# A change to a kernel

A Trainium2 kernel in raw Bass. Each change is traced through the code before it is run; then its result is given, and at the end why.

## The inputs

From the reference program:

~~~python
D_MODEL = 1024
BATCH = 1
SEQ = 512
DEPTH = 1
CHUNK = 64
N_PREV_CHUNKS = 8
BAND = (N_PREV_CHUNKS + 1) * CHUNK
HEAD_DIM = 64
H_A = 8
H_B = 4
V_DIM_B = 2 * HEAD_DIM
W_A = H_A * HEAD_DIM
QK_B = H_B * 2 * HEAD_DIM
W_B = H_B * V_DIM_B
REL_CLIP = 128
N_REL = 2 * REL_CLIP + 1
ROT_DIM = HEAD_DIM // 4
ROPE_THETA = 500000.0
D_FF = 4 * D_MODEL
Q_BLOCK = 128
LN_EPS = 1e-5
RMS_EPS = 1e-5
NEG_INF = -1e30
DEEPNORM_ALPHA = (2.0 * DEPTH) ** 0.25
DEEPNORM_BETA = (8.0 * DEPTH) ** -0.25
N_GATES = 2
IN_COLS = 3 * W_A + 2 * QK_B + W_B + N_GATES * D_MODEL
GDN_HEADS = 4
GDN_HEAD_DIM = 128
GDN_WIDTH = GDN_HEADS * GDN_HEAD_DIM
GDN_CONV = 4
GDN_CHUNK = 64
DIL_HEADS = 8
DIL_HEAD_DIM = 64
DIL_WIDTH = DIL_HEADS * DIL_HEAD_DIM
DIL_PATTERNS = ((128, 1), (512, 4), (2048, 16))
BAND_BLOCK = 128
MIX_WIDTH = GDN_WIDTH + DIL_WIDTH
IN_COLS_2 = 3 * GDN_WIDTH + GDN_WIDTH + 2 * GDN_HEADS + 3 * DIL_WIDTH
D_FF_2 = 2816
FFN_CONV = 3
EPS = 1e-6
_drawn_inputs = setup_inputs
def setup_inputs(seed=0):
    out = dict(first_inputs(seed))
    for name, value in second_inputs(seed + 1).items():
        if name != "x":
            out[name + "_2"] = value
    return out
def setup_inputs(seed=0):
    import zlib
    import numpy as np
    out = dict(_drawn_inputs(seed))
    spreads = {}
    factors = {'b_gate': 5.35,
     'rel_bias': 2.824,
     'lambda_q1': 64.0,
     'lambda_q2': 3.346,
     'lambda_k2': 5.142,
     'subln_g': 3.553,
     'norm1_w_2': 3.73,
     'gdn_norm_w_2': 6.157,
     'norm2_w_2': 10.81,
     'final_norm_w_2': 8.017}
    for name, (base, spread) in spreads.items():
        noise = np.random.default_rng([zlib.crc32(name.encode()), seed]).standard_normal(out[name].shape)
        drawn = base * np.exp(spread * noise) if base else spread * noise
        out[name] = __import__('jax').numpy.asarray(drawn.astype(out[name].dtype))
    for name, factor in factors.items():
        out[name] = (out[name] * factor).astype(out[name].dtype)
    return out
~~~

## The kernel

This version passes the check below. Parts that the changes do not touch are left out, as marked.

~~~python
import math
from contextlib import ExitStack
import numpy as np
import concourse.bass as bass
from concourse import mybir
F32 = mybir.dt.float32
F32R = mybir.dt.float32r
I32 = mybir.dt.int32
ALU = mybir.AluOpType
ACT = mybir.ActivationFunctionType
AX = mybir.AxisListType
S = 512
D = 1024
ALPHA = 2.0 ** 0.25
LAM_INIT = 0.8 - 0.6 * math.exp(-0.3 * 0)
NEG = -1e30
LOW = -3e38
PCOLS = {}
_at = 0
for _name, _n in (("b_gate", 16), ("ln1_g", 8), ("ln1_b", 8), ("ln2_g", 8), ("ln2_b", 8), ("n1", 8), ("n2", 8),
                  ("nf", 8), ("conv", 48), ("fconv", 132), ("subln", 1), ("gdn", 1)):
    PCOLS[_name] = _at
    _at += _n
NP = _at
NROW = 4 * 64 + 8
C_ID, C_PERM, C_MEAN, C_ONE, C_DIAG = range(5)
G_TRI, G_BLK, G_H0, G_H1, G_INC, G_ID, G_LEV = range(7)
N_G = G_LEV + 6
def shape_constants():
    p = np.arange(128)[:, None]
    f = np.arange(128)[None, :]
    c = np.zeros((128, 5, 128), np.float32)
    c[:, C_ID] = p == f
    for base in (0, 64):
        for m in range(8):
            c[base + m + 8, C_PERM, base + m] = -1.0
            c[base + m, C_PERM, base + m + 8] = 1.0
    c[:, C_MEAN] = 1.0 / D
    c[:, C_ONE] = 1.0
    c[:, C_DIAG] = np.where((f // 64) <= (p // 64), 0.0, NEG)
    g = np.zeros((128, N_G, 128), np.float32)
    same = (p // 64) == (f // 64)
    g[:, G_TRI] = same & (p <= f)
    g[:, G_BLK] = same
    g[:, G_H0] = p < 64
    g[:, G_H1] = p >= 64
    i, j = p % 64, np.arange(64)[None, :]
    g[:, G_INC, :64] = np.where(i <= j, 0.0, NEG)
    g[:, G_ID, :64] = i == j
    g[:, G_ID, 64:72] = (p % 32) == np.arange(8)[None, :]
    for n in range(6):
        s = 1 << n
        g[:, G_LEV + n, :64] = ((i // (2 * s)) == (j // (2 * s))) & ((i % (2 * s)) < s) & ((j % (2 * s)) >= s)
    strips = np.zeros((128, 2, 512), np.float32)
    j = np.arange(512)[None, :]
    strips[:, 0, 384:] = c[:, C_DIAG]
    dist = p + 384 - j
    mult = ((dist >= 0) & (dist <= 128)).astype(np.float64)
    mult += (dist >= 0) & (dist % 4 == 0)
    mult += (dist >= 0) & (dist % 16 == 0)
    strips[:, 1] = np.where(mult > 0, np.log(np.maximum(mult, 1)), NEG)
    d = np.arange(128) % 64
    inv = (np.float32(500000.0) ** (-np.arange(0, 16, 2, dtype=np.float32) / np.float32(16))).astype(np.float32)
    freq = np.where(d < 16, inv[d % 8], np.float32(0)).astype(np.float32)[:, None]
    return c.reshape(128, -1), g.reshape(128, -1), strips.reshape(128, -1), freq
PANELS = [("w_in", i) for u in range(4) for i in (u, 4 + u, 8 + u)]
PANELS += [("w_in", i) for u in range(4) for i in (12 + u, 16 + u, 20 + u)]
PANELS += [("w_in", 24 + i) for i in range(16)]
PANELS += [("w_ab", i) for i in range(8)]
PANELS += [("w_o", i) for i in range(8)]
def ff_order(total, group, ahead):
    seq, done, groups = [], 0, -(-total // group)
    for g in range(groups):
        want = min(total, group * (g + 1) + ahead)
        while done < want:
            seq.append(("up", done))
            done += 1
        seq.append(("down", g))
    return seq
# ... lines 80 to 83 left out
CONVS = (4, 5, 6, 7, 0, 1, 2, 3, 8, 9, 10, 11)
QKV_2 = [(u, j) for u in range(8, 12) for j in range(3)]
def qkv_2(u, j):
    return "w_in_2", 16 + 4 * j + u - 8
# ... lines 88 to 98 left out
NTH = {p: n for n, p in enumerate(PANELS)}
RAW = 4
HL = 4
BEGUN = 3
LOW_AT = 3
def steps_of(name):
    return {"w_down_end": 6}.get(name, 8)
def k_order(name):
    return (4, 5, 6, 7, 0, 1, 2, 3) if name == "w_o_2" else tuple(range(steps_of(name)))
STEPS_A, STEPS_B, STEPS_GATE = 1, 2, 2
STEPS_UNIT = (2, 1, 1, 2, 1, 1)
STEPS_DECAYS = (2, 3, 3)
STEPS_INVERSE = (6, 6)
STEPS_SCAN = (8, 8)
def order_of_work():
    work, side, later = [], [], []
    st = {"loads": 0, "splits": 0, "lows": 0, "taken": 0, "done": 0}
    def do(*item):
        work.append(item)
    def flush():
        while later:
            later.pop(0)()
    def run(gens, n):
        while n > 0 and gens:
            try:
                next(gens[0])
                n -= 1
            except StopIteration:
                gens.pop(0)
    def load_weights():
        do("load", st["loads"])
        st["loads"] += 1
    def ready_weights(upto):
        while st["splits"] < min(len(PANELS), upto) and st["splits"] - HL < st["done"]:
            while st["loads"] < min(len(PANELS), st["splits"] + RAW):
                load_weights()
            do("split", st["splits"])
            st["splits"] += 1
    def low_weights(upto=None):
        while st["lows"] < (st["splits"] if upto is None else min(upto, st["splits"])):
            do("low", st["lows"])
            st["lows"] += 1
    def take(name, i):
        n = st["taken"]
        assert PANELS[n] == (name, i), (PANELS[n], name, i)
        ready_weights(n + HL)
        if st["lows"] <= n:
            low_weights()
        st["taken"] += 1
        return n
    def project(name, i, steps=0, flush_at=3, then=None, between=()):
        n = take(name, i)
        many = steps_of(name)
        do("panel", n)
        for p, k in enumerate(k_order(name)):
            do("mm", n, k)
            if p == many - 1:
                st["done"] = n + 1
            if p == LOW_AT:
                low_weights()
            if p == flush_at:
                flush()
            for q, *item in between:
                if q == p:
                    do(*item)
            if p < many - 1:
                run(side, steps * (p + 1) // many - steps * p // many)
        if then is not None:
            do(*then)
        run(side, steps - steps * (many - 1) // many)
        return n
# ... lines 170 to 230 left out
    def unit_a(u):
        do("strip", u)
        yield from heads(u)
    def unit_b(u):
# ... lines 235 to 249 left out
        do("feat", u)
    def start(to, unit, u):
        do("vturn", u)
        to.append(unit(u))
    def rope_tables():
        do("angles")
        yield
        for table in ("cos", "sin"):
            do("turns", table)
            yield
            do("rest", table)
            yield
            do(table)
# ... lines 263 to 274 left out
            do("ring", "P", (0, 1))
            do("ring", "S", (3, 2))
        later.append(lambda u=u: start(side, unit_a, u))
    do("lambda")
    run(tables, 9)
    do("subln")
    for u in range(4, 8):
        n = project("w_in", 8 + u, STEPS_B)
        do("ropein", n)
        later.append(lambda n=n: do("rope", n))
        n = project("w_in", 12 + u, STEPS_B)
        do("ropein", n)
        later.append(lambda n=n: do("rope", n))
        n = project("w_in", 16 + u, STEPS_B)
        do("plain", n)
        later.append(lambda u=u: start(side, unit_b, u))
    do("halfgate")
    for i in range(16):
        n = project("w_in", 24 + i, STEPS_GATE)
        do("gate", n)
    run(side, 999)
    do("ring", "P", (1, 2, 4, 0))
# ... lines 297 to 303 left out
        for half in (range(4), range(4, 8)):
# ... lines 305 to 314 left out
    def residual(name, tag, sums):
        first = project_first([(name, i) for i in range(BEGUN)])
        for i in range(8):
            n = first[i] if i < BEGUN else project(name, i)
            do(tag, n)
            do("sum", sums, i)
# ... lines 321 to 354 left out
    for kind, i in FF1:
# ... lines 356 to 374 left out
    def conv_ends_at(j):
        return j if j < 5 else 2 * j - 5
# ... lines 377 to 439 left out
    def gdn_decays():
        for i in range(8):
            for kind, h in (("decay1", i), ("decay2", i - 1), ("lower", i - 2), ("level1", i - 4)):
                if 0 <= h < 4:
                    do(kind, h)
            if i in (5, 7):
                do("inv0", (5, 7).index(i))
            yield
# ... lines 448 to 472 left out
    def gdn_scan():
        for s in range(10):
            if s > 0:
                do("scan1", s)
                if s > 1:
                    do("sqg", s - 1)
                yield
            if s < 8:
                do("scan2", s)
                yield
    def last_units():
        yield from heads(10)
        yield from heads(11)
    def in_turn(live):
        while live:
            for g in list(live):
                try:
                    next(g)
                except StopIteration:
                    live.remove(g)
            yield
# ... lines 494 to 517 left out
    def taps3():
        m = started.pop(0)
        do("taps3", m)
        if m >= 22:
            later.append(lambda: do("gated2", m - 22))
    def conv3(m):
        do("conv3", m)
        if started:
            taps3()
        started.append(m)
    for kind, i in FF2:
# ... lines 529 to 560 left out
WORK = order_of_work()
RANK = {}
# ... lines 563 to 566 left out
def at(*item):
    return RANK[item]
SHARED = {
# ... lines 570 to 606 left out
}
VALUES = {}
for _shared, _kinds in SHARED.items():
    _count = 0
    for _item in WORK:
        for _name in _kinds.get(_item, _kinds.get(_item[0], ())):
            _count += 1
            VALUES[(_name, *_item)] = _shared, _count
RING_OF = {"panel": "P", "panelb": "P", "score": "S", "babank": "S", "baturn": "S", "vturn": "T", "turn": "T",
           "rope": "T", "feat": "T", "obank": "O", "vtok": "O", "means": "O", "lnrows": "O", "rmsrows": "O",
           "lnmean": "S", "lnstat": "X", "rmsstat": "X", "tokens2": "U", "turnk": "U", "turnq": "U", "decay1": "D", "kk": "S",
           "kq": "T", "inv0": "D", "inva": "I", "invb": "I", "solve": "I", "solvek": "I",
           "scan1": "C", "scan2": "C", "scano": "Q", "scan2odd": "Q", "gated": "T", "sums2": "S", "rowcopy": "X", "idle": "S"}
SECOND = {"decay2": ("kk", "kq"), "scan2": ("scan2odd",)}
PAIRED = ("inv0", "inva", "invb", "solve", "solvek")
def place_banks():
    rings, bank, before, holds = {"X": (5,), "Q": (7,), "U": (7,)}, {}, {}, {}
    turn = dict.fromkeys("PSTOXQUCDI", 0)
    def place(item):
        ring = RING_OF[item[0]]
        b = rings[ring][turn[ring] % len(rings[ring])]
        turn[ring] += 1
        bank[item] = b
        before[item] = holds.get(b)
        holds[b] = item
    for item in WORK:
# ... lines 633 to 653 left out
BANK, BEFORE = place_banks()
def unit_kind(u):
    return "heads" if u < 4 or u >= 8 else "maps"
def panel_of(u, j):
    return NTH["w_in", 4 * j + u] if u < 4 else NTH["w_in", 12 + 4 * j + u - 4] if u < 8 else NTH["w_in_2", 16 + 4 * j + u - 8]
HOMES = {u: (8 + u % 4, 12 + u % 4, 20 + u % 2, 16 + u % 4) for u in range(8)}
HOMES |= {8: (29, 30, 31, 28), 9: (36, 37, 31, 39), 10: (40, 41, 31, 42), 11: (43, 44, 31, 35)}
XF = 49
SCORES = [x for x in WORK if x[0] == "score"]
TURNS = [x for x in WORK if x[0] == "turn"]
SCORE_NO = {x: r for r, x in enumerate(SCORES)}
TURN_NO = {x: r for r, x in enumerate(TURNS)}
N_AB = 64
N_AB_TURNS = 48
def p_home(u, i):
    r = SCORE_NO["score", u, i]
    return (22 if u < 8 else XF if u < 10 else 24) + r % 4
def pt_home(u, i):
    r = TURN_NO["turn", u, i]
    return ((26, 27, 28, 48) if u < 8 else (XF + 4, XF + 5, XF + 6, XF + 7) if u < 10 else (32, 33, 34, XF + 10))[r % 4]
LEVELS = []
# ... lines 675 to 679 left out
def unit_of(n):
    return UNIT_OF[n]
UNIT_OF = {panel_of(u, j): (u, j) for u in range(12) for j in range(3)}
GATE_HOMES = (41, 42, 43, 44, 45, 46, 47, 32, 33, 34, 35, 20, 21, 37, 38, 39)
STRIP_B, COS, SIN, ANG, TURN = 36, 37, 38, 39, 40
JUNK = 31
SUM1, SUM2, SQ, SUM1_ALL = 22, 23, 24, 27
RELU, SQUARE = 28, 31
CG, WBA, R1 = 45, 44, 38
KTM, VTM, QTM, GK, GQ = 0, 4, 8, 12, 16
CU, CT, BAF = 20, 23, 28
DEC, EG, LT, AT, GT = 32, 8, 24, 20, 32
STATE, UU, STRIP_D = 8, 10, 48
Z, ZZ, JUNK_D = (29, 30, 36, 37), (28, 39), 46
X2 = 12
U3, C3, R2, R3 = 24, 27, 39, 40
HID = [(2 * j, 2 * j + 1) for j in range(8)] + [(32, 33)]
HID2 = [(16 + 2 * j, 17 + 2 * j) for j in range(9)]
SM = {}
_at = 0
for _name, _n in (("soft", 96), ("freq", 1), ("lam", 8), ("lt", 128), ("sub", 1), ("half", 16), ("warm", 1), ("ss", 32),
                  ("ln", 32), ("rms", 16), ("cw", 48), ("rn", 32), ("ba", 32), ("bet", 16), ("al", 16), ("e1", 16),
                  ("w1", 16), ("gg", 16), ("ngc", 16), ("gam", 16), ("kend", 16), ("gend", 32), ("ea", 4), ("tmp1", 16),
                  ("gs", 64), ("nf", 1), ("gains", 16)):
    SM[_name] = _at
    _at += _n
N_SM = _at
class Waits:
    def __init__(self, e):
        self.e, self.seen = e, {}
    def wait_ge(self, sem, value):
        if value > self.seen.get(sem.name, 0):
            self.e.wait_ge(sem, value)
            self.seen[sem.name] = value
class Signals(dict):
    def __init__(self, nc, ctx):
        super().__init__()
        self.nc, self.ctx = nc, ctx
    def __missing__(self, name):
        self[name] = self.ctx.enter_context(self.nc.semaphore(f"s_{name}"))
        return self[name]
def build(nc, a, out):
    ctx = ExitStack()
    with ctx:
        def sb(name, shape, dt=F32):
            return ctx.enter_context(nc.sbuf_tensor(name, shape, dt))
        Fm = sb("Fm", [128, 49, 512])
        Rm = sb("Rm", [128, 22, 512], F32R)
        with nc.sbuf_tensor("Xr", [128, 12, 512], F32R) as Xr:
            pass
        Xf = sb("Xf", [128, 12, 512])
        Wraw = sb("Wraw", [128, RAW, 1024])
        Whi = sb("Whi", [128, HL, 1024], F32R)
        Wlo = sb("Wlo", [128, HL, 1024], F32R)
        CC = sb("CC", [128, 5, 128])
        par = sb("par", [128, NP])
        rowp = sb("rowp", [128, NROW])
        sm = sb("sm", [128, N_SM])
        banks = [ctx.enter_context(nc.psum_tensor(f"bank{i}", [128, 512], F32)) for i in range(8)]
        SG = Signals(nc, ctx)
        def sig(name, *item):
            shared, value = VALUES[(name, *item)]
            return SG[shared], value
        ident, perm, mean_m, ones, diagm = (CC[:, i, :] for i in (C_ID, C_PERM, C_MEAN, C_ONE, C_DIAG))
        x2_dram = a["x2_scratch"]
        def F(i):
            return Fm[:, i, :] if i < XF else Xf[:, i - XF, :]
        def R(i):
            return Rm[:, i, :] if i < 22 else Xr[:, i - 22, :]
        def G(i):
            return Xf[:, i, :]
        def bank(*item):
            return banks[BANK[item]][:, :]
        def small(name, first=0, n=1):
            return sm[:, SM[name] + first:SM[name] + first + n]
        def col(name, i=0):
            return par[:, PCOLS[name] + i:PCOLS[name] + i + 1]
        def cg(n):
            return F(CG + n // 4)[:, 128 * (n % 4):128 * (n % 4) + 128]
        def by_tile(ap):
            return ap.rearrange("p (t f) -> p t f", t=4)
        def every_tile(ap, n=128):
            return ap.unsqueeze(1).broadcast_to([128, 4, n])
        def each_column(ap, n=128):
            return ap.unsqueeze(2).broadcast_to([128, 4, n])
        def tiles4():
            return [(i, slice(128 * i, 128 * i + 128)) for i in range(4)]
        def square(t):
            return slice(64 * t, 64 * t + 64)
        def half(r):
            return slice(64 * r, 64 * r + 64)
        def squares(p):
            return [(2 * p + m, t, m ^ r) for r in range(2) for t in range(4) for m in range(2)]
        def decay_mask(h):
            return G(8 + 3 * (h // 2))[:, 256 * (h % 2):256 * (h % 2) + 256]
        def inverse(h):
            return G(3 * h + 1)
        XT, XN = slice(0, 256), slice(256, 512)
        def chunks_at(s):
            return [(2 * p + m, s - m) for p in range(2) for m in range(2) if 0 <= s - m < 8]
        def pair(h):
            return slice(128 * (h // 2), 128 * (h // 2) + 128)
        def by_pair(ap):
            return ap.rearrange("p (q c) -> p q c", q=2)
        def scan_home(s):
            b = (s // 2) % 4
            return Fm[:, VTM + s % 2:VTM + s % 2 + 3:2, 128 * b:128 * b + 128]
        def rows_at(s):
            return half(0) if s == 0 else half(1) if s in (1, 8) else slice(0, 128)
        def scan_u(h, c):
            if c == 0:
                return F(VTM + h)[half(0), 0:128]
            return F(UU + (c + h % 2) % 2)[half(c % 2), pair(h)]
        def soft(u, name, i, n=1):
            c = 48 * (u % 2) + 8 * ("mx", "nm", "su", "rs", "cf").index(name) + i
            return small("soft", c, n)
        def gated_home(k):
            return 24 + 2 * k if k < 4 else 16 + 2 * (k - 4)
        def head_home(u):
            return 16 + 2 * u if u < 4 else gated_home(u - 4)
# ... lines 800 to 840 left out
        def low_part(n):
            return SG["w_lo"], at("low", n)
# ... lines 843 to 867 left out
        def let_go(item):
# ... lines 869 to 876 left out
                return [sig("baf", "baf")]
            if kind == "baturn":
                return [sig("ba", "baturn")]
            if kind == "sums2":
                return [sig("gs", "gates2", 4)]
            if kind == "vturn":
                return [(SG["vt"], at(*item))]
            if kind == "turn":
                return [(SG["pt"], at(*item))]
            if kind == "rope":
                return [(SG["ropesin"], at(*item))]
            if kind == "feat":
                return [(SG["feat_hi"], at(*item)), (SG["feat_lo"], at(*item))]
            if kind == "obank":
                return [(SG["head_hi"], at("headout", *i)), (SG["head_lo"], at("headout", *i))]
            if kind == "vtok":
                return [(SG["vnormed"], at(*item))]
            if kind == "means":
                return [(SG["centred"], at("centre", i[0], 7))]
            if kind == "lnrows":
# ... lines 897 to 940 left out
        def made(u, j):
            n = panel_of(u, j)
            if u >= 8:
                return SG["scaled"], at("scaled", u, j)
            if u >= 4 and j < 2:
                return SG["roped"], at("rope", n)
            return SG["plain"], at("plain", n)
        def p_freed(u, i):
            if unit_kind(u) == "heads":
                return SG["turned"], at("turn", u, i)
            if i % 2:
                return SG["mixed_p"], at("mix", u, i)
            return SG["turned"], at("turn", u, i + 1)
        def pt_freed(u, i):
            if unit_kind(u) == "heads":
                return SG["valued"], at("value", u, i // 2)
            return SG["vtoked"], at("vtok", u, i)
        def rope_home(n):
            u, j = unit_of(n)
            return HOMES[u][j]
        def affined(norm, j):
            if norm == 0 or j % 2:
                return SG["affine"], at("affine", norm, j)
            return SG["affine_v"], at("affinev", norm, j)
        def sum_src(tag, j):
            return F(j if tag < 3 else X2 + j)
        def summed(tag, j):
            if tag == 0:
                return SG["mixed"], at("mixed", NTH["w_o", j])
            if tag == 1:
                return SG["down"], at("down", NTH["w_ff2", 24 + j])
            if tag == 2:
                return affined(1, j)
            if tag == 3:
                return SG["mixed2"], at("mixed2", NTH["w_o_2", j])
            return SG["down2"], at("down2", NTH["w_down_end", j])
        def sq_rank(tag, j):
            return 7 * tag + j - 1
        def sq_freed(r):
            tag, j = r // 7, r % 7 + 1
            return (SG["sum2"], 6 * tag + j) if j < 7 else (SG["sum2_last"], tag + 1)
        def stat_used(tag):
            return sig("lnstat", "lnstat", tag - 1) if tag < 3 else sig("rmsstat", "rmsstat", tag - 1)
        def level_home(h, n):
            return (EG if n % 2 else DEC) + h
        def level_made(h, n):
            return SG["level"], LEVELS.index((h, n)) + 1
        def c3_freed(r):
            j = r // 2
            return (SG["hid2_lo"], at("gated2", j)) if r % 2 == 0 else (SG["hidden2"], at("gated2", j))
        def q_freed(w, u, j):
            if 4 <= u < 8 and j < 2:
                w.wait_ge(SG["scored"], at("score", u - 4, 7))
            if 2 <= u < 8 and j == 2:
                w.wait_ge(SG["vturned"], at("vturn", u - 2))
        def tensor_engine(e):
            w = Waits(e)
            def mm(o, l, r, first=True, last=True):
                return e.matmul(o, l, r, start=first, stop=last)
            def tr(o, x):
                return e.transpose(o, x, ident)
            def bank_free(*item):
                if BEFORE[item] is not None:
                    for s, v in let_go(BEFORE[item]):
                        w.wait_ge(s, v)
            for what, *i in WORK:
# ... lines 1007 to 1050 left out
                elif what == "vturn":
                    u, = i
                    w.wait_ge(*made(u, 2))
                    bank_free("vturn", u)
                    w.wait_ge(SG["consts"], 80)
                    b, v = bank("vturn", u), F(HOMES[u][2])
                    for _, s in tiles4():
                        m = tr(b[:, s], v[:, s])
                    m.then_inc(SG["vturned"], 1)
                elif what == "rope":
                    n, = i
                    w.wait_ge(SG["ropein"], at("ropein", n))
                    bank_free("rope", n)
                    w.wait_ge(SG["consts"], 80)
                    mm(bank("rope", n), perm, F(rope_home(n))).then_inc(SG["permuted"], 1)
                elif what == "score":
                    u, j = i
                    t, m = j // 2, j % 2
                    n = 128 * (t + 1)
                    w.wait_ge(*made(u, 0))
                    w.wait_ge(*made(u, 1))
                    bank_free("score", u, j)
                    mm(bank("score", u, j)[:, 0:n], F(HOMES[u][0])[64 * m:64 * m + 64, 128 * t:128 * t + 128],
                       F(HOMES[u][1])[64 * m:64 * m + 64, 0:n]).then_inc(SG["scored"], 1)
                elif what == "turn":
# ... lines 1076 to 1082 left out
                    bank_free("turn", u, j)
                    w.wait_ge(SG["consts"], 80)
                    b = bank("turn", u, j)
                    for k in range(j // 2 + 1):
# ... lines 1087 to 1094 left out
                    o, vv = bank("obank", u), by_tile(F(HOMES[u][3]))
# ... lines 1096 to 1106 left out
                    o, pt, vv = bank("vtok", u, j)[:, 0:128], F(pt_home(u, j)), by_tile(F(HOMES[u][3]))
# ... lines 1108 to 1110 left out
                elif what == "feat":
                    u, = i
                    w.wait_ge(SG["rmsed"], at("rmsb", u))
                    w.wait_ge(*sig("sub", "subln"))
                    bank_free("feat", u)
                    b, src = bank("feat", u), F(29 + u % 2)
# ... lines 1117 to 1119 left out
                elif what == "means":
# ... lines 1121 to 1124 left out
                    w.wait_ge(*summed(norm, 7))
                    mm(bank("means", norm), mean_m, sum_src(norm, 7), False, True).then_inc(SG["p_norm"], 1)
                elif what == "lnmean":
                    norm, = i
# ... lines 1129 to 1345 left out
        def scalar_engine(e):
            w = Waits(e)
            def act(o, x, func=ACT.Copy, **kw):
                return e.activation(o, x, func, **kw)
            def panel(n):
                w.wait_ge(SG["panel"], n + 1)
                return bank("panel", n)
            for what, *i in WORK:
# ... lines 1354 to 1364 left out
                elif what == "plain":
# ... lines 1366 to 1368 left out
                    q_freed(w, u, j)
                    act(F(HOMES[u][j]), b, scale=0.125 if j == 0 else 1.0).then_inc(SG["plain"], 1)
                elif what == "ropein":
                    n, = i
                    b = panel(n)
                    u, j = unit_of(n)
                    q_freed(w, u, j)
                    act(F(HOMES[u][j]), b, scale=0.125 if j == 0 else 1.0).then_inc(SG["ropein"], 1)
                elif what == "vturn":
                    u, = i
# ... lines 1379 to 1384 left out
                elif what == "exp":
                    u, t = i
                    w.wait_ge(SG["neg"], at("exp", u, t))
                    for j in (2 * t, 2 * t + 1):
                        p = F(p_home(u, j))[:, 0:128 * (t + 1)]
                        act(p, p, ACT.Exp, bias=soft(u, "nm", j), accum_out=soft(u, "su", j)).then_inc(SG["exped"], 1)
                elif what == "turn":
                    u, j = i
# ... lines 1393 to 1398 left out
                elif what == "headout":
                    u, = i
                    w.wait_ge(SG["valued"], at("value", u, 3))
                    act(R(head_home(u)), bank("obank", u)).then_inc(SG["head_hi"], 1)
                elif what == "cos":
                    w.wait_ge(*sig("angle", "rest", "cos"))
                    act(F(COS), F(COS), ACT.Sin).then_inc(SG["a_small"], 1)
                elif what == "sin":
                    w.wait_ge(*sig("angle", "rest", "sin"))
                    act(F(SIN), F(SIN), ACT.Sin).then_inc(SG["a_small"], 1)
                elif what == "lambda":
                    w.wait_ge(*sig("lam_sums", "lambda"))
                    act(small("lam", 2, 2), small("lam", 0, 2), ACT.Exp).then_inc(SG["a_small"], 1)
                elif what == "rmsb":
                    u, = i
                    w.wait_ge(SG["vnormed"], at("vtok", u, 7))
                    src, junk = F(29 + u % 2), F(JUNK)
                    for t, s in tiles4():
                        act(junk[:, 0:128], src[:, s], ACT.Square,
                            accum_out=small("ss", 4 * (u % 2) + t)).then_inc(SG["sq_b"], 1)
                        w.wait_ge(SG["sq_b"], 4 * (u - 4) + t + 1)
                    w.wait_ge(SG["ssr_b"], at("rmsb", u))
                    v = small("ss", 4 * (u % 2), 4)
                    act(v, v, ACT.Sqrt).then_inc(SG["rs_b"], 1)
                elif what == "feat":
                    u, = i
                    w.wait_ge(SG["feated"], at("feat", u))
                    act(R(16 + 2 * u).rearrange("p (r n) -> p r n", n=4), bank("feat", u).rearrange("p (n r) -> p r n", n=4),
                        scale=small("sub")).then_inc(SG["feat_hi"], 1)
                elif what == "gate":
                    n, = i
                    j = PANELS[n][1] - 24
                    b = panel(n)
                    w.wait_ge(*sig("half", "halfgate"))
                    if 7 <= j < 11:
                        w.wait_ge(SG["masked"], at("score", 3, 7))
                    if 11 <= j < 13:
                        w.wait_ge(SG["vturned"], at("vturn", 7))
                    if j >= 13:
                        w.wait_ge(SG["roped"], at("rope", panel_of(7, 1)))
                    act(F(GATE_HOMES[j]), b, ACT.Tanh, bias=small("half", j), scale=0.5).then_inc(SG["gate"], 1)
                elif what == "merge":
                    j, = i
                    w.wait_ge(SG["gates_added"], at("merge", j))
                    act(R(2 * j), F(GATE_HOMES[j])).then_inc(SG["merged_hi"], 1)
                elif what == "sum":
                    tag, j = i
                    w.wait_ge(*summed(tag, j))
                    if j == 7:
                        w.wait_ge(SG["consts"], 80)
                        act(small("warm"), ones[:, 0:1], ACT.Sqrt)
                    if j == 0:
# ... lines 1451 to 1464 left out
                elif what == "affine":
# ... lines 1466 to 1468 left out
                    w.wait_ge(SG["y_hi" if norm == 0 else "x2_hi"], j + 1)
                    act(F(j), F(j), ACT.Identity, bias=col(b, j), scale=col(g, j)).then_inc(SG["affine"], 1)
                elif what == "splity":
                    j, = i
                    w.wait_ge(SG["normed"], at("normed", 0, j))
                    act(R(16 + 2 * j), F(j), ACT.Identity, bias=col("ln1_b", j), scale=col("ln1_g", j)).then_inc(SG["y_hi"], 1)
                elif what == "relu2":
                    j, = i
# ... lines 1477 to 1628 left out
        def vector_engine(e):
            w = Waits(e)
            steps = [0]
            def tt(o, x, y, op):
                return e.tensor_tensor(o, x, y, op)
            def ts(o, x, s1, op0, s2=None, op1=None):
                if op1 is None:
                    return e.tensor_scalar(o, x, s1, None, op0)
                return e.tensor_scalar(o, x, s1, s2, op0, op1)
            def stt(o, x, s, y, op0, op1):
                return e.scalar_tensor_tensor(out=o, in0=x, scalar=s, in1=y, op0=op0, op1=op1)
            def own(instruction):
                steps[0] += 1
                instruction.then_inc(SG["v_step"], 1)
                w.wait_ge(SG["v_step"], steps[0])
            def panel(n, item="panel"):
                w.wait_ge(SG["panel"], n + 1)
                return bank(item, n)
            for what, *i in WORK:
# ... lines 1648 to 1657 left out
                elif what == "angles":
                    w.wait_ge(SG["consts"], 80)
                    own(e.tensor_copy(F(ANG), F(COS).bitcast(I32)))
                    w.wait_ge(SG["consts"], 80)
                    own(ts(F(ANG), F(ANG), small("freq"), ALU.mult))
                elif what == "turns":
# ... lines 1664 to 1678 left out
                elif what == "lambda":
                    lt, lam = small("lt", 0, 128), small("lam", 0, 8)
                    w.wait_ge(SG["consts"], 80)
                    tt(lt[:, 0:64], rowp[:, 0:64], rowp[:, 64:128], ALU.mult)
                    own(tt(lt[:, 64:128], rowp[:, 128:192], rowp[:, 192:256], ALU.mult))
                    e.tensor_reduce(lam[:, 0:2], lt.rearrange("p (a n) -> p a n", a=2), AX.X, ALU.add).then_inc(SG["v_small"], 1)
                    w.wait_ge(*sig("lam_exp", "lambda"))
                    own(tt(lam[:, 5:6], lam[:, 3:4], lam[:, 2:3], ALU.subtract))
                    own(ts(lam[:, 4:5], lam[:, 5:6], -LAM_INIT, ALU.add))
                elif what == "subln":
                    w.wait_ge(SG["consts"], 80)
                    ts(small("sub"), col("subln"), 1.0 - LAM_INIT, ALU.mult).then_inc(SG["v_small"], 1)
                elif what == "rope":
                    n, = i
                    u, j = unit_of(n)
                    f, g = F(HOMES[u][j]), F(39 + at("rope", n) % 2)
                    w.wait_ge(SG["permuted"], at("rope", n))
                    w.wait_ge(*sig("sin", "sin"))
                    tt(g, bank("rope", n), F(SIN), ALU.mult).then_inc(SG["ropesin"], 1)
                    w.wait_ge(SG["ropesin"], at("rope", n))
                    w.wait_ge(SG["ropecos"], at("rope", n))
                    tt(f, f, g, ALU.add).then_inc(SG["roped"], 1)
                elif what == "score":
                    u, j = i
                    n = 128 * (j // 2 + 1)
                    w.wait_ge(SG["scored"], at("score", u, j))
                    r = SCORE_NO["score", u, j]
                    if r >= 4:
# ... lines 1707 to 1719 left out
                    if j % 2:
                        w.wait_ge(SG["masked"], at("score", u, j))
                        ts(soft(u, "nm", j - 1, 2), soft(u, "mx", j - 1, 2), -1.0, ALU.mult).then_inc(SG["neg"], 1)
                elif what == "norm":
                    u, t = i
                    w.wait_ge(SG["exped"], at("score", u, 2 * t + 1))
                    own(e.reciprocal(soft(u, "rs", 2 * t, 2), soft(u, "su", 2 * t, 2)))
                    for j in (2 * t, 2 * t + 1):
                        p = F(p_home(u, j))[:, 0:128 * (t + 1)]
                        ts(p, p, soft(u, "rs", j), ALU.mult).then_inc(SG["normed_p"], 1)
                elif what == "mix":
                    u, j = i
# ... lines 1732 to 1735 left out
                    p1, p2 = F(p_home(u, j - 1))[:, 0:n], F(p_home(u, j))[:, 0:n]
                    stt(p1, p2, soft(u, "cf", j), p1, ALU.mult, ALU.add).then_inc(SG["mixed_p"], 1)
                elif what == "vtok":
                    u, j = i
                    t = j // 2
                    own(e.reciprocal(soft(u, "rs", j - 1), soft(u, "su", j - 1)))
                    w.wait_ge(SG["vtoked"], at("vtok", u, j))
                    if u >= 6:
                        w.wait_ge(SG["feated"], at("feat", u - 2))
                    ts(F(29 + u % 2)[:, 128 * t:128 * t + 128], bank("vtok", u, j)[:, 0:128], soft(u, "rs", j - 1),
                       ALU.mult).then_inc(SG["vnormed"], 1)
# ... lines 1747 to 1755 left out
                elif what == "headout":
                    u, = i
                    home = head_home(u)
                    w.wait_ge(SG["head_hi"], at("headout", u))
                    tt(R(home + 1), bank("obank", u), R(home).bitcast(F32), ALU.subtract).then_inc(SG["head_lo"], 1)
                elif what == "feat":
                    u, = i
# ... lines 1763 to 2098 left out
                elif what == "conv3":
                    m, = i
                    r = RANK["conv3", m] - 1
                    b = panel(NTH["w_up", m])
                    w.wait_ge(*sig("rows", "rmsrows", 3))
                    if r >= 3:
                        w.wait_ge(SG["taps3"], 2 * r - 4)
# ... lines 2106 to 2133 left out
                elif what == "store" and i[0] not in (2, 5):
                    j, = i
                    w.wait_ge(SG["final"], j + 1)
                    w.wait_ge(*sig("rmsrows", "rmsrows", 4))
                    tt(F(X2 + j), F(X2 + j), bank("rmsrows", 4), ALU.mult).then_inc(SG["out_v"], 1)
        def pool_engine(e):
            w = Waits(e)
            def tt(o, x, y, op):
                return e.tensor_tensor(o, x, y, op)
            def level(h, n):
                tt(by_tile(F(level_home(h, n))[:, 0:256]), by_tile(F(LT + h)[:, 0:256]), every_tile(cg(G_LEV + n)[:, 0:64], 64),
                   ALU.mult).then_inc(SG["level"], 1)
            for what, *i in WORK:
                if what == "strip":
                    u, = i
                    w.wait_ge(SG["consts"], 80)
                    for m in range(2):
                        s = F(32 + 2 * (u % 2) + m)[:, 384:512]
                        w.wait_ge(SG[f"strip{2 * (u % 2) + m}"], 16 * (u // 2 + 1))
                        tt(s, s, diagm, ALU.add).then_inc(SG["strip_masked"], 1)
                elif what == "rope":
                    n, = i
                    f = F(rope_home(n))
                    w.wait_ge(SG["permuted"], at("rope", n))
                    w.wait_ge(*sig("cos", "cos"))
                    tt(f, f, F(COS), ALU.mult).then_inc(SG["ropecos"], 1)
                elif what == "merge":
                    j, = i
                    ga, gb = F(GATE_HOMES[j]), F(GATE_HOMES[8 + j])
                    w.wait_ge(SG["merge_a"], at("merge", j))
                    w.wait_ge(SG["merge_b"], at("merge", j))
                    tt(ga, ga, gb, ALU.add).then_inc(SG["gates_added"], 1)
                elif what == "sum":
                    tag, j = i
                    if j == 0 and tag < 2:
                        w.wait_ge(*summed(tag, 0))
                        if tag == 1:
                            w.wait_ge(*sig("means", "means", 0))
                            w.wait_ge(*sig("lnstat", "lnstat", 0))
                        e.tensor_copy(F(SUM1), sum_src(tag, 0)).then_inc(SG["sum1_first"], 1)
# ... lines 2174 to 2184 left out
                elif what == "lower":
                    h, = i
                    w.wait_ge(*sig("lt", "lower", h))
                    w.wait_ge(*sig("attn", "lower", h))
                    level(h, 0)
# ... lines 2190 to 2210 left out
                elif what == "store" and i[0] in (2, 5):
                    j, = i
                    w.wait_ge(SG["final"], j + 1)
                    w.wait_ge(*sig("rows", "rmsrows", 4))
                    tt(F(X2 + j), F(X2 + j), F(R3), ALU.mult).then_inc(SG["out_p"], 1)
        def sync_engine(e):
            w = Waits(e)
            def dma(sem, o, x):
                e.dma_start(o, x).then_inc(sem, 16)
            for what, *i in WORK:
# ... lines 2221 to 2227 left out
                    dma(SG[f"landed{n % RAW}"], Wraw[:, n % RAW, 0:width], a[name][j])
                elif what == "loadx":
                    j, = i
                    dma(SG[f"x_landed{j}"], F(j), a["x"][128 * j:128 * j + 128, :])
                elif what == "consts":
                    dma(SG["consts"], CC[:, :, :], a["cc"].rearrange("p (n c) -> p n c", c=128))
                    dma(SG["consts"], par[:, :], a["par"])
                    dma(SG["consts"], rowp[:, :], a["rows"].partition_broadcast(128))
                elif what == "freq":
                    dma(SG["consts"], small("freq"), a["freq"])
                    dma(SG["consts"], F(COS).bitcast(I32), a["positions"].partition_broadcast(128))
                elif what == "strip":
                    u, = i
                    if u >= 2:
                        w.wait_ge(SG["masked"], at("score", u - 2, 7))
                    for m in range(2):
                        dma(SG[f"strip{2 * (u % 2) + m}"], F(32 + 2 * (u % 2) + m), a["relb"][2 * u + m])
                elif what == "subln":
                    dma(SG["strip_bd"], F(STRIP_B), a["strips"][:, 0:512])
                elif what == "gdnconsts":
                    w.wait_ge(SG["gates_added"], at("merge", 7))
# ... lines 2249 to 2256 left out
                elif what == "stripd":
                    w.wait_ge(SG["vtoked"], at("vtok", 7, 7))
                    dma(SG["strip_bd"], F(STRIP_D), a["strips"][:, 512:1024])
                elif what == "reload":
# ... lines 2261 to 2275 left out
        def _(e):
            sync_engine(e)
        @block.scalar
        def _(e):
            scalar_engine(e)
        @block.vector
        def _(e):
            vector_engine(e)
        @block.gpsimd
        def _(e):
            pool_engine(e)
        @block.tensor
        def _(e):
            tensor_engine(e)
def panels(w):
    k, n = w.shape
    return np.ascontiguousarray(w.reshape(k // 128, 128, n // 128, 128).transpose(2, 1, 0, 3)).reshape(n // 128, 128, k)
def by_group(w, first, last, group):
    return np.concatenate([panels(w[128 * g:128 * (g + group)]) for g in range(first, last, group)])
def columns(v):
    return v.reshape(-1, v.shape[-1] // 128, 128).transpose(2, 1, 0).reshape(128, -1)
def by_distance(rel):
    falling = np.concatenate([np.repeat(rel[:, 256:257], 383, axis=1), rel[:, :0:-1]], axis=1)
    return np.ascontiguousarray(np.stack([falling[:, 127 - p:639 - p] for p in range(128)], axis=1))
def kernel(**inputs):
# ... lines 2301 to 2304 left out
    cc, cg, strips, freq = shape_constants()
# ... lines 2306 to 2330 left out
    for name, x in arrays.items():
        maps[f"in_{name}_dram"] = x
        args[name] = nc.dram_tensor(f"in_{name}_dram", x.shape, mybir.dt.from_np(x.dtype), kind="ExternalInput").ap()
    args["x2_scratch"] = nc.dram_tensor("x2_scratch", (D, S), F32).ap()
    out = nc.dram_tensor("out_0_dram", (D, S), F32, kind="ExternalOutput").ap()
# ... lines 2336 to 2339 left out
~~~

## The check

Each version is built for the chip and then run in the instruction-level simulator with its race detector on. The run must end, and the outputs must be finite and agree with the reference within bounds. A version can fail by a data race, a semaphore race, a deadlock, NaN or inf, wrong values, a read of memory that it has not written, or a refusal by the build. The simulator fills memory that was never written with NaN and refuses most reads of bytes that still belong to an earlier tile.

## Change 1, to the kernel above

~~~diff
--- before.py
+++ after.py
@@ -23,18 +23,14 @@
     _at += _n
 NP = _at
 NROW = 4 * 64 + 8
-C_ID, C_PERM, C_MEAN, C_ONE, C_DIAG = range(5)
+C_ID, C_MEAN, C_ONE, C_DIAG = range(4)
 G_TRI, G_BLK, G_H0, G_H1, G_INC, G_ID, G_LEV = range(7)
 N_G = G_LEV + 6
 def shape_constants():
     p = np.arange(128)[:, None]
     f = np.arange(128)[None, :]
-    c = np.zeros((128, 5, 128), np.float32)
+    c = np.zeros((128, 4, 128), np.float32)
     c[:, C_ID] = p == f
-    for base in (0, 64):
-        for m in range(8):
-            c[base + m + 8, C_PERM, base + m] = -1.0
-            c[base + m, C_PERM, base + m + 8] = 1.0
     c[:, C_MEAN] = 1.0 / D
     c[:, C_ONE] = 1.0
     c[:, C_DIAG] = np.where((f // 64) <= (p // 64), 0.0, NEG)
@@ -61,7 +57,7 @@
     strips[:, 1] = np.where(mult > 0, np.log(np.maximum(mult, 1)), NEG)
     d = np.arange(128) % 64
     inv = (np.float32(500000.0) ** (-np.arange(0, 16, 2, dtype=np.float32) / np.float32(16))).astype(np.float32)
-    freq = np.where(d < 16, inv[d % 8], np.float32(0)).astype(np.float32)[:, None]
+    freq = np.stack([np.where(d < 16, inv[d % 8], np.float32(0)), np.where(d < 8, -1, 1)], 1).astype(np.float32)
     return c.reshape(128, -1), g.reshape(128, -1), strips.reshape(128, -1), freq
 PANELS = [("w_in", i) for u in range(4) for i in (u, 4 + u, 8 + u)]
 PANELS += [("w_in", i) for u in range(4) for i in (12 + u, 16 + u, 20 + u)]
@@ -281,9 +277,11 @@
     for u in range(4, 8):
         n = project("w_in", 8 + u, STEPS_B)
         do("ropein", n)
+        do("ropeswap", n)
         later.append(lambda n=n: do("rope", n))
         n = project("w_in", 12 + u, STEPS_B)
         do("ropein", n)
+        do("ropeswap", n)
         later.append(lambda n=n: do("rope", n))
         n = project("w_in", 16 + u, STEPS_B)
         do("plain", n)
@@ -613,7 +611,7 @@
             _count += 1
             VALUES[(_name, *_item)] = _shared, _count
 RING_OF = {"panel": "P", "panelb": "P", "score": "S", "babank": "S", "baturn": "S", "vturn": "T", "turn": "T",
-           "rope": "T", "feat": "T", "obank": "O", "vtok": "O", "means": "O", "lnrows": "O", "rmsrows": "O",
+           "feat": "T", "obank": "O", "vtok": "O", "means": "O", "lnrows": "O", "rmsrows": "O",
            "lnmean": "S", "lnstat": "X", "rmsstat": "X", "tokens2": "U", "turnk": "U", "turnq": "U", "decay1": "D", "kk": "S",
            "kq": "T", "inv0": "D", "inva": "I", "invb": "I", "solve": "I", "solvek": "I",
            "scan1": "C", "scan2": "C", "scano": "Q", "scan2odd": "Q", "gated": "T", "sums2": "S", "rowcopy": "X", "idle": "S"}
@@ -697,7 +695,7 @@
 HID2 = [(16 + 2 * j, 17 + 2 * j) for j in range(9)]
 SM = {}
 _at = 0
-for _name, _n in (("soft", 96), ("freq", 1), ("lam", 8), ("lt", 128), ("sub", 1), ("half", 16), ("warm", 1), ("ss", 32),
+for _name, _n in (("soft", 96), ("freq", 2), ("lam", 8), ("lt", 128), ("sub", 1), ("half", 16), ("warm", 1), ("ss", 32),
                   ("ln", 32), ("rms", 16), ("cw", 48), ("rn", 32), ("ba", 32), ("bet", 16), ("al", 16), ("e1", 16),
                   ("w1", 16), ("gg", 16), ("ngc", 16), ("gam", 16), ("kend", 16), ("gend", 32), ("ea", 4), ("tmp1", 16),
                   ("gs", 64), ("nf", 1), ("gains", 16)):
@@ -731,7 +729,7 @@
         Wraw = sb("Wraw", [128, RAW, 1024])
         Whi = sb("Whi", [128, HL, 1024], F32R)
         Wlo = sb("Wlo", [128, HL, 1024], F32R)
-        CC = sb("CC", [128, 5, 128])
+        CC = sb("CC", [128, 4, 128])
         par = sb("par", [128, NP])
         rowp = sb("rowp", [128, NROW])
         sm = sb("sm", [128, N_SM])
@@ -740,7 +738,7 @@
         def sig(name, *item):
             shared, value = VALUES[(name, *item)]
             return SG[shared], value
-        ident, perm, mean_m, ones, diagm = (CC[:, i, :] for i in (C_ID, C_PERM, C_MEAN, C_ONE, C_DIAG))
+        ident, mean_m, ones, diagm = (CC[:, i, :] for i in (C_ID, C_MEAN, C_ONE, C_DIAG))
         x2_dram = a["x2_scratch"]
         def F(i):
             return Fm[:, i, :] if i < XF else Xf[:, i - XF, :]
@@ -883,8 +881,6 @@
                 return [(SG["vt"], at(*item))]
             if kind == "turn":
                 return [(SG["pt"], at(*item))]
-            if kind == "rope":
-                return [(SG["ropesin"], at(*item))]
             if kind == "feat":
                 return [(SG["feat_hi"], at(*item)), (SG["feat_lo"], at(*item))]
             if kind == "obank":
@@ -1057,12 +1053,6 @@
                     for _, s in tiles4():
                         m = tr(b[:, s], v[:, s])
                     m.then_inc(SG["vturned"], 1)
-                elif what == "rope":
-                    n, = i
-                    w.wait_ge(SG["ropein"], at("ropein", n))
-                    bank_free("rope", n)
-                    w.wait_ge(SG["consts"], 80)
-                    mm(bank("rope", n), perm, F(rope_home(n))).then_inc(SG["permuted"], 1)
                 elif what == "score":
                     u, j = i
                     t, m = j // 2, j % 2
@@ -1405,7 +1395,7 @@
                     act(F(COS), F(COS), ACT.Sin).then_inc(SG["a_small"], 1)
                 elif what == "sin":
                     w.wait_ge(*sig("angle", "rest", "sin"))
-                    act(F(SIN), F(SIN), ACT.Sin).then_inc(SG["a_small"], 1)
+                    act(F(SIN), F(SIN), ACT.Sin, scale=small("freq", 1)).then_inc(SG["a_small"], 1)
                 elif what == "lambda":
                     w.wait_ge(*sig("lam_sums", "lambda"))
                     act(small("lam", 2, 2), small("lam", 0, 2), ACT.Exp).then_inc(SG["a_small"], 1)
@@ -1692,9 +1682,11 @@
                     n, = i
                     u, j = unit_of(n)
                     f, g = F(HOMES[u][j]), F(39 + at("rope", n) % 2)
-                    w.wait_ge(SG["permuted"], at("rope", n))
-                    w.wait_ge(*sig("sin", "sin"))
-                    tt(g, bank("rope", n), F(SIN), ALU.mult).then_inc(SG["ropesin"], 1)
+                    w.wait_ge(*sig("cos", "cos"))
+                    r = at("rope", n)
+                    w.wait_ge(SG[f"swapped{r % 2}"], 64 * ((r + 1) // 2))
+                    tt(g, g, F(SIN), ALU.mult).then_inc(SG["ropesin"], 1)
+                    tt(f, f, F(COS), ALU.mult).then_inc(SG["ropecos"], 1)
                     w.wait_ge(SG["ropesin"], at("rope", n))
                     w.wait_ge(SG["ropecos"], at("rope", n))
                     tt(f, f, g, ALU.add).then_inc(SG["roped"], 1)
@@ -2151,12 +2143,6 @@
                         s = F(32 + 2 * (u % 2) + m)[:, 384:512]
                         w.wait_ge(SG[f"strip{2 * (u % 2) + m}"], 16 * (u // 2 + 1))
                         tt(s, s, diagm, ALU.add).then_inc(SG["strip_masked"], 1)
-                elif what == "rope":
-                    n, = i
-                    f = F(rope_home(n))
-                    w.wait_ge(SG["permuted"], at("rope", n))
-                    w.wait_ge(*sig("cos", "cos"))
-                    tt(f, f, F(COS), ALU.mult).then_inc(SG["ropecos"], 1)
                 elif what == "merge":
                     j, = i
                     ga, gb = F(GATE_HOMES[j]), F(GATE_HOMES[8 + j])
@@ -2234,8 +2220,19 @@
                     dma(SG["consts"], par[:, :], a["par"])
                     dma(SG["consts"], rowp[:, :], a["rows"].partition_broadcast(128))
                 elif what == "freq":
-                    dma(SG["consts"], small("freq"), a["freq"])
+                    dma(SG["consts"], small("freq", 0, 2), a["freq"])
                     dma(SG["consts"], F(COS).bitcast(I32), a["positions"].partition_broadcast(128))
+                elif what == "ropeswap":
+                    n, = i
+                    r = at("ropeswap", n)
+                    w.wait_ge(SG["ropein"], at("ropein", n))
+                    if r < 3:
+                        w.wait_ge(*sig("sin", "sin"))
+                    else:
+                        w.wait_ge(SG["roped"], r - 2)
+                    f, g = F(rope_home(n)), F(39 + r % 2)
+                    for to, of in ((0, 8), (8, 0), (64, 72), (72, 64)):
+                        dma(SG[f"swapped{r % 2}"], g[to:to + 8, :], f[of:of + 8, :])
                 elif what == "strip":
                     u, = i
                     if u >= 2:
~~~

### Trace

1. Hunks in order.
- Constants: `C_PERM` goes, CC shrinks from 5 to 4 blocks, and the permutation fill is removed.
- `freq` becomes [128, 2]. Column 1 is -1 where `d < 8`, else 1.
- WORK: `do("ropeswap", n)` is added after each of the eight `ropein`s.
- `RING_OF`: `rope` leaves ring T. `SM` gives `freq` two columns. CC's shape and the `perm` name change.
- `let_go`: the rope case is removed. Tensor: the permutation matmul and `permuted` are removed.
- Scalar: `sin` takes `scale=small("freq", 1)`.
- Vector rope: waits on `cos` and `swapped{0,1}`, then runs two products and the add.
- Pool: the rope product is removed.
- Sync: `freq` moves two columns, and `ropeswap` issues four 8-row DMAs from f to g.

2. Is the rotation the same? The old matrix had `c[base + m + 8, C_PERM, base + m] = -1.0`, so out[m] = -f[m+8] and out[m+8] = f[m], for bases 0 and 64. The pairs (0,8),(8,0),(64,72),(72,64) give g[0:8]=f[8:16], g[8:16]=f[0:8], and likewise at 64. The minus sign must come from SIN. Here d = p % 64, so rows 0-7 and 64-71 have scale -1 and sin(-a) = -sin(a). Rows 8-15 and 72-79 keep +sin. The four quarters match the old signs.

3. Does the scaled activation read valid data? The Trainium skill's ScalarE page allows a [128,1] per-partition scale and applies func(scale * in + bias). `small("freq", 1)` is `sm[:, SM+1:SM+2]`, one column. Its writer is the widened `freq` DMA. Vector waited for `consts` 80 in `angles` (3 + 2 DMAs, 16 each, still five), and scalar waits for `sig("angle", "rest", "sin")`, which vector raises later. The order is transitive. Other `small("freq")` uses still get column 0, and `lam` shifts with `SM`, so nothing overlaps.

4. Constant shapes: cc is 4*128 wide and `"p (n c) -> p n c", c=128` gives n=4, matching CC. `ident, mean_m, ones, diagm` take indices 0..3. No printed use of `perm` remains. Stacking float and int yields float64, then float32, with unchanged frequencies. CC loses 512 bytes per partition and `sm` gains 4.

5. What lies in the rows of g that no DMA writes (16-63, 80-127)? g is F(40) for r=1 and F(39) for r=2, the old TURN and ANG. `angles` writes F(ANG) in full. The lines for `turns` and `rest` are left out, so TURN's exact content is not visible. For d >= 16 the frequency is 0, so angles there are 0 and SIN is sin(0), multiplied by stale table scratch. Could the scratch be NaN, as negative integer bits viewed as float would be? With angle 0, or a quarter turn for cosine, the turn count is not negative, so the printed frequency argues against it. After the first in-place product those rows hold zero products and stay so for r=3..8. In these rows f becomes f*COS + 0, as before.

6. Ordering of the swap, r=1. Sync waits for `ropein` (scalar has written all of f), then for `sin`, hence for vector's `rest` on sin, so the DMAs into F(40) follow the table work. Vector waits `swapped1` >= 64*1. r=2 uses F(39) and `swapped0` >= 64*(3//2)=64. r=3 uses F(40), waits `roped` >= 1, and vector waits `swapped1` >= 128. Middle trip r=5: slot 40, `roped` >= 3, threshold 192. Last r=8: slot 39, `roped` >= 6, `swapped0` >= 64*(9//2)=256. Four DMAs of 16 per trip, four trips per semaphore, total 256. All agree.

7. Can shared increments fill a threshold early? Four DMAs share a semaphore, and the Trainium skill's DMA page warns that partial completions from several in flight can satisfy a wait. Here each threshold is the full total of everything issued on it: trip r+2 is issued only after `roped` >= r, and rope r waited for the full 64 of its group. No later group contributes to an earlier wait. Closed by `w.wait_ge(SG["roped"], r - 2)`.

8. Vector's reads and writes. `tt(g, g, F(SIN), ...)`: does it need `sin`, which it no longer waits for? Sync waited for `sin` before the first swap and stays in order, and the completed DMA carries that order through `swapped`. COS has its own wait. `tt(f, f, F(COS), ...)` overwrites f only after all four DMAs reading f finished. The add waits `ropesin` and `ropecos` at rank r, both now from vector, so the same-engine read-after-write is covered by semaphores. All operands are float32 SBUF on 128 partitions, starting at partition 0.

9. Rank match: `at("ropeswap", n)` and `at("rope", n)` must agree. Swaps follow projection order. Ropes are appended in that order and flushed at p=3 of the next projection, giving 1..8 in both. The RANK lines are left out, but `at` already serves every kind by item.

10. Could sync stall forever? Ropeswap 3 needs `roped` 1. Rope 1 is flushed inside the project of `12 + u`, before ropeswap 2 enters WORK. Every swap wait names an earlier item, and vector's rope waits for a swap already in WORK. Weight loads behind the swap are delayed, not tied in a cycle. `sin`'s place is partly left out (the lines that start `rope_tables`), but `run(tables, 9)` precedes this loop, and the old vector rope needed it by then.

11. Waits gone with removed blocks. Tensor's `permuted` had waiters only in the removed or replaced rope code, among printed lines. Score for u in 4..7 waits `made`, which is `roped`, and this now follows the swap DMAs that read the homes. Vturn and turn keep their own `consts` wait. Pool's later merge waits `merge_a` and `merge_b`. Gates 13..15 overwrite COS, SIN and F(39) after `roped` at `rope(7,1)`, rank 8, so all vector reads and DMA writes are done. Nothing writes F(40) in that stretch in printed code.

12. PSUM: removing rope changes which T bank some of the `turn` items get. `place` computes `before[item] = holds.get(b)` from the new sequence and `bank_free` waits for that holder, so reuse stays guarded. The selecting lines of `place_banks` are left out and cannot be judged.

13. Is an 8-row SBUF-to-SBUF DMA legal? Rows go through dim 0, the last dim is 512 contiguous float32, and dtypes match. It is issued from SP, with few descriptors and no cast. Source f and destination g are different slots of `Fm`.

14. Weighing: no fault follows from the printed lines. The riskiest access is the DMA write into g while an older rope may still read it. It is closed by the `roped` wait for r >= 3 and by the `sin` wait for r < 3. The residual risk is stale scratch in unswapped rows and the unseen bank placement. The forecast is that the version passes.

Verdict before the run: it passes the check (chance of passing: 87 in 100).

### Result

The version passed the check.

## Why change 1 passed

A near version failed with a semaphore race:

~~~text
SemaphoreRace: SP (I-198) increments semaphore 122:s_swapped from 448 to 464 and is not ordered after DVE (I-3153)'s wait for it >= 448, which can be met by SP (I-189) (incremented it to 400), SP (I-190) (incremented it to 416), SP (I-191) (incremented it to 432), SP (I-192) (incremented it to 448) and also by SP (I-190) (incremented it to 416), SP (I-191) (incremented it to 432), SP (I-192) (incremented it to 448) and this update: on hardware the wait may pass after either.
~~~

From that version to this one:

~~~diff
--- before.py
+++ after.py
@@ -1684,5 +1684,6 @@
                     f, g = F(HOMES[u][j]), F(39 + at("rope", n) % 2)
                     w.wait_ge(*sig("cos", "cos"))
-                    w.wait_ge(SG["swapped"], 64 * at("rope", n))
+                    r = at("rope", n)
+                    w.wait_ge(SG[f"swapped{r % 2}"], 64 * ((r + 1) // 2))
                     tt(g, g, F(SIN), ALU.mult).then_inc(SG["ropesin"], 1)
                     tt(f, f, F(COS), ALU.mult).then_inc(SG["ropecos"], 1)
@@ -2232,5 +2233,5 @@
                     f, g = F(rope_home(n)), F(39 + r % 2)
                     for to, of in ((0, 8), (8, 0), (64, 72), (72, 64)):
-                        dma(SG["swapped"], g[to:to + 8, :], f[of:of + 8, :])
+                        dma(SG[f"swapped{r % 2}"], g[to:to + 8, :], f[of:of + 8, :])
                 elif what == "strip":
                     u, = i
~~~

The place that could most easily have broken is counting swap completions while two swaps are in flight. Besides its own `ropein`, which for swap 8 rope 7 does not order, swap r from r = 3 on waits only for `roped` >= r - 2, so swap 8 may start once rope 6 is done, before rope 7 has passed its wait.

The near version counted all swaps on one `swapped`, and rope 7 waited for 64 * 7 = 448. The message matches: the SP increment from 448 to 464 is swap 8's first DMA, unordered after the DVE wait for 448. Swap 7's I-190 to I-192 plus that increment could also meet the wait, with I-189 still outstanding. The DMA page of the Trainium skill gives the rule: DMAs in flight that share a semaphore can fill a wait early, so each in-flight slot needs its own.

Here `SG[f"swapped{r % 2}"]` separates the two. Rope 7 waits for `swapped1` >= 64 * 4 = 256, and swap 8 adds only to `swapped0`. The next swap on the same semaphore as swap r is r + 2. It waits for `w.wait_ge(SG["roped"], r - 2)`, that is `roped` >= r, which rope r raises only after its own wait. No later group can therefore reach an earlier threshold. The four DMAs of one swap share a semaphore safely, because the wait asks for the full total of 64 per swap.

The trace in hindsight. The forecast was right. Step 7 decided it: thresholds 64, 128, 192 and 256 on each semaphore are full totals, and the `roped` wait keeps swap r + 2 behind rope r's wait. Step 6's numbers recount correctly, r = 8 giving 64 * 4 = 256. Step 5 rested partly on left-out lines for the content of TURN, step 9 on the left-out RANK lines, step 10 partly on the left-out lines that start `rope_tables`, and step 12 on the left-out selection in `place_banks`. The pass settles, for the simulator and these inputs, that the unswapped rows spoiled no output, that the swap caused no deadlock and that the bank placement holds. It settles nothing about the chip.

To carry over. When DMAs into alternating buffers replace an ordered engine step, check how far the issuing queue may run ahead of the waiter: each group that can be in flight at once and is waited for separately needs its own semaphore, and the next group on that semaphore must be ordered after the earlier wait or after the increments that wait counted.
